# A change to a kernel

A Trainium2 kernel in raw Bass. Each change is traced through the code before it is run; then its result is given, and at the end why.

## The inputs

From the reference program:

~~~python
D_MODEL = 1024
BATCH = 1
SEQ = 512
DEPTH = 1
DEC_BATCH = 8
DEC_SEQ = 4
PAST_LEN = 4096
PAGE_SIZE = 128
MIX_WIDTH = 2 * D_MODEL
SSD_WIDTH = MIX_WIDTH // 2
SSD_HEAD_DIM = 64
SSD_HEADS = SSD_WIDTH // SSD_HEAD_DIM
SSD_GROUPS = 2
SSD_STATE = 64
SSD_CHUNK = 128
SSD_CONV_DIM = SSD_WIDTH + 2 * SSD_GROUPS * SSD_STATE
LRU_WIDTH = MIX_WIDTH - SSD_WIDTH
LRU_BLOCKS = 16
LRU_BLOCK_DIM = LRU_WIDTH // LRU_BLOCKS
LRU_C = 8.0
CONV_W = 4
IN_PROJ_DIM = SSD_WIDTH + SSD_CONV_DIM + SSD_HEADS + 2 * LRU_WIDTH
PEER_HEADS = 8
PEER_KEYS = 128
PEER_EXPERTS = PEER_KEYS * PEER_KEYS
PEER_TOPK = 16
PEER_QDIM = 256
PEER_HALF = PEER_QDIM // 2
PEER_BLOCK = 256
PLE_DIM = 256
EPS = 1e-6
kernel_name = 'hymba_ssd_rglru_peer_step'
~~~

The reference program's inputs, by name, type and shape:

~~~text
x_prompt: float32 [1, 512, 1024]
x_sample: float32 [8, 4, 1024]
state_ssd: float32 [1, 8, 16, 64, 64]
state_ssd_conv: float32 [1, 8, 3, 1280]
state_lru: float32 [1, 8, 1024]
state_lru_conv: float32 [1, 8, 3, 1024]
p_prompt: float32 [1, 1, 512, 256]
p_sample: float32 [1, 8, 4, 256]
norm_mix: float32 [1, 1024]
w_in: float32 [1, 1024, 4368]
conv_ssd_w: float32 [1, 4, 1280]
conv_ssd_b: float32 [1, 1280]
dt_bias: float32 [1, 16]
a_log: float32 [1, 16]
d_skip: float32 [1, 16]
norm_ssd: float32 [1, 1024]
conv_lru_w: float32 [1, 4, 1024]
conv_lru_b: float32 [1, 1024]
w_rgate: float32 [1, 16, 64, 64]
b_rgate: float32 [1, 1024]
w_igate: float32 [1, 16, 64, 64]
b_igate: float32 [1, 1024]
lru_lambda: float32 [1, 1024]
norm_lru: float32 [1, 1024]
w_out: float32 [1, 2048, 1024]
norm_ffn: float32 [1, 1024]
peer_wq: float32 [1, 1024, 2048]
peer_keys: float32 [1, 8, 2, 128, 128]
peer_u: float32 [1, 16384, 1024]
peer_v: float32 [1, 16384, 1024]
norm_ple_gate: float32 [1, 1024]
w_ple_gate: float32 [1, 1024, 1024]
w_ple_proj: float32 [1, 256, 1024]
norm_ple_out: float32 [1, 1024]
norm_final: float32 [1024]
~~~

## The kernel

This version passes the check below. Parts that the changes do not touch are left out, as marked.

~~~python
import concourse.bass as bass
from concourse import mybir
from contextlib import ExitStack
F32 = mybir.dt.float32
F32R = mybir.dt.float32r
BF16 = mybir.dt.bfloat16
U32 = mybir.dt.uint32
ALU = mybir.AluOpType
ACT = mybir.ActivationFunctionType
AX = mybir.AxisListType
ds = bass.ds
P = 128
D = 1024
ND = D // P
NP = 512
NB, LB = 8, 4
T = NP + NB * LB
HT = T // 2
CW = 4
NH, HD, NS, NG = 16, 64, 64, 2
HG = NH // NG
NC = NP // P
NXS = (D + 2 * NG * NS) // P
NXC = NXS + ND
PADP = CW - 1 + NP
PADT = PADP + NB * (CW - 1 + LB)
NCV = PADT - (CW - 1)
EPS = 1e-6
PH, PK, TK = 8, 128, 16
# ... lines 30 to 37 stand in the diff
NGB = DT // GTK
NU = DT // 4
NCD = 80
GCOL = NDB * 64 + TK
IDC = 160
XL0, GA0, ZZ0, XB0, OL0, OS0 = 1, 9, 17, 25, 35, 43
NW = OS0 + ND
# ... lines 45 to 50 left out
for _name, _n in [("norm_mix", ND), ("conv_w", CW * NXC), ("conv_b", NXC), ("norm_ssd", ND), ("b_r", ND),
# ... lines 52 to 68 left out
class Shared:
    def __init__(self, nc, ctx):
        self.nc, self.ctx, self.named = nc, ctx, {}
        base = (nc.sbuf_base + 63) // 64 * 64
        (self.h, self.ident, self.ones, self.par, self.epsc), self.free = plan(
            nc, base, ("h", [P, ND, T], F32), ("ident", [P, P], F32), ("ones", [P, P], F32),
            ("par", [P, NCOL], F32), ("epsc", [P, 1], F32))
        self.free = (self.free + 63) // 64 * 64
        self.PS = ctx.enter_context(nc.psum_tensor("PS", [P, 8, 512], F32))
# ... lines 78 to 81 left out
    def pair(self, s, m=P):
        return self.PS[0:m, 2 * s:2 * s + 2, 0:HT]
# ... lines 84 to 86 left out
    def norm_act(self, a, r, src, sq, rstd, ready=None, more=0):
        S = self.sem
        for k in range(ND):
            if r * ND + k >= 2:
                a.wait_ge(S("sq_free"), r * ND + k - 1)
            if ready:
                a.wait_ge(S(ready), more + k + 1)
            a.activation(sq[:, k % 2, :], src[:, k, :], ACT.Square).then_inc(S("sq_ready"), 1)
        a.wait_ge(S("sq_free"), (r + 1) * ND)
        if r >= 1:
            a.wait_ge(S("normed"), r * ND)
        a.activation(halves(rstd[:, :]), self.pair(3), ACT.Sqrt, scale=1.0 / D, bias=self.epsc[:, 0:1]
                     ).then_inc(S("root"), 1)
    def norm_pe(self, pe, r, sq):
        S = self.sem
        for k in range(ND):
            pe.wait_ge(S("sq_ready"), r * ND + k + 1)
            for q in range(2):
                m = pe.matmul(self.pair(3)[:, q, :], self.ones[:, :], sq[:, k % 2, q * HT:(q + 1) * HT],
                              start=(k == 0), stop=(k == ND - 1))
            m.then_inc(S("sq_free"), 1)
    def norm_dve(self, v, r, src, dst, g, rstd):
        S = self.sem
        v.wait_ge(S("root"), r + 1)
# ... lines 111 to 117 left out
        self.S, self.uw, self.vn = sh.sem, uw, vn
# ... lines 119 to 138 left out
def mixer(nc, sh, ring, x, wm, par, head, w_rg, w_ig, conv_in, s0, lru0, ssd_p, ssd_s, conv_o, lru_o):
    S, PS, pair, col = sh.sem, sh.PS, sh.pair, sh.col
    h, ident, ones, epsc, par_sb = sh.h, sh.ident, sh.ones, sh.epsc, sh.par
    SL = ND * T * 4
    def at(name, offset, shape, dt=F32):
        return nc.alloc_sbuf_tensor_at(name, shape, dt, offset=offset)
    def after(offset, size):
        return offset + (size + 63) // 64 * 64
    (xl, gg, sq, cin, cout, mask, mask2, TM, nacm, lv, lo_), A2 = plan(
        nc, sh.free, ("xl", [P, ND, T], F32), ("gg", [P, ND, T], F32), ("sq", [P, 2, T], F32),
        ("cin", [P, NXC, NB, CW - 1], F32), ("cout", [P, NXC, 27], F32), ("mask", [P, P], F32),
# ... lines 150 to 158 left out
    A6 = A5 + NXS * T * 4
    A7 = after(A6, 4 * PADT * 4)
# ... lines 161 to 165 left out
    xn = at("xn", A2 + SL, [P, ND, T])
    xhi = at("xhi", A2, [P, ND, T], F32R)
    xlo = at("xlo", A2 + SL, [P, ND, T], F32R)
    ylh = at("ylh", sh.free, [P, ND, T], F32R)
    yll = at("yll", sh.free + SL, [P, ND, T], F32R)
    ig = at("ig", AT, [P, ND, T])
    av = at("av", AT + SL, [P, 4, T])
    th = at("th", AT + SL + SL // 2, [P, 4, T])
    rg = at("rg", A5, [P, ND, T])
    dtw = at("dtw", A5, [NH, 6, T])
    smask = at("smask", A5 + 6 * T * 4, [NH, T])
    wr = at("wr", A4, [P, ND, P])
    wi = at("wi", A4 + 4096, [P, ND, P])
    dts, acs, eacs, wts = [at(nm, A4 + 8192 + q * T * 4, [NH, T]) for q, nm in
                           enumerate(("dts", "acs", "eacs", "wts"))]
    sz = at("sz", A4, [P, ND, T])
    xs = at("xs", A5, [P, NXS, T])
    xpad = at("xpad", A6, [P, 2, PADT])
    ctmp = at("ctmp", A6 + (2 * PADT * 4 + 31) // 32 * 32, [P, 2, PADT])
# ... lines 185 to 190 left out
    L = [at("L0", LA, [P, NH, P]), at("L1", LA + 8192, [P, NH, P]),
         at("L2", A2, [P, NH, P]), at("L3", A2 + 8192, [P, NH, P])]
    s0s = at("s0s", LA, [P, HG, NB, HD])
# ... lines 194 to 198 left out
    assert _ <= AT
    sq8 = at("sq8", A2, [P, ND, T])
    sq8l = at("sq8l", AT + SL, [P, ND, T])
# ... lines 202 to 207 stand in the diff
    eacd = nc.dram_tensor("eacd", [NC, NH, P], F32, kind="Internal").ap()
    acss = nc.dram_tensor("acss", [NH, 32], F32, kind="Internal").ap()
    eacss = nc.dram_tensor("eacss", [NH, 32], F32, kind="Internal").ap()
# ... lines 211 to 216 left out
    def sync(sp):
# ... lines 218 to 220 left out
            sp.dma_start(Wr[:, n % 2, :, :], wm[n, :, :, :]).then_inc(S("wf%d" % (n % 2)), 16)
        def spread(dst, src, parts, sem):
            sp.dma_start(dst, src.partition_broadcast(parts)).then_inc(S(sem), 16)
# ... lines 224 to 230 stand in the diff
        load(0)
        load(1)
# ... lines 233 to 235 left out
        for n in range(2, NW):
# ... lines 237 to 243 left out
            if n == 12:
                sp.wait_ge(S("spa"), 9)
                for dst, dss, src in ((acsd, acss, acs), (eacd, eacss, eacs)):
# ... lines 247 to 249 left out
            if n == 31:
                sp.wait_ge(S("root"), 2)
# ... lines 252 to 258 left out
                    spread(ces[g * 64:g * 64 + 64, :, :].rearrange("p j l -> p (j l)"),
                           eacss[g * HG:(g + 1) * HG, :].rearrange("j l -> (j l)"), 64, "abs")
# ... lines 261 to 273 stand in the diff
                sp.wait_ge(S("ymm"), 2)
                spread_e(3)
# ... lines 276 to 280 left out
        sp.wait_ge(S("mm"), OS0 + 5)
# ... lines 282 to 286 left out
    def pool(g):
        k = S("const")
        g.memset(ones[:, :], 1.0).then_inc(k, 1)
# ... lines 290 to 336 left out
        def tails(i):
            s = i % 2
            g.wait_ge(S("evac"), 3 * (i + 1))
            g.tensor_copy(cout[:, chan(i), 0:3], xpad[:, s, NP:PADP]).then_inc(S("cout_s"), 1)
            g.tensor_copy(cout[:, chan(i), 3:27].rearrange("p (b t) -> p b t", b=NB),
                          xpad[:, s, PADP:PADT].rearrange("p (b t) -> p b t", b=NB)[:, :, LB:LB + CW - 1]
                          ).then_inc(S("cout_s"), 1)
# ... lines 344 to 346 left out
        for i in range(NXC):
            tails(i)
            if i + 2 < NXC:
# ... lines 350 to 354 left out
        g.wait_ge(S("act_c"), 2 * NXC)
# ... lines 356 to 359 left out
    def tensor(pe):
        def pair_free(n):
# ... lines 362 to 364 left out
            elif i is not None:
# ... lines 366 to 370 left out
            elif n < OS0:
                pe.wait_ge(S("ole"), n - OL0 + 1)
            else:
                pe.wait_ge(S("ose"), 2 * (n - OS0 + 1))
        def tile(n):
            s = n % 2
            m = NH if n == 0 else P
            b_hi, b_lo = (xhi, xlo) if n < OL0 else (ylh, yll) if n < OS0 else (yh, yl)
# ... lines 379 to 381 left out
            for k in range(ND):
# ... lines 383 to 386 left out
                if n == OS0:
                    pe.wait_ge(S("sll"), ND + k + 1)
                for w_sb, x_sb, first, last in ((Whi, b_hi, k == 0, False), (Whi, b_lo, False, False),
                                                (Wlo, b_hi, False, k == ND - 1)):
                    for q in range(2):
                        r = pe.matmul(pair(s, m)[:, q, :], w_sb[:, s, k, 0:m], x_sb[:, k, q * HT:(q + 1) * HT],
                                      start=first, stop=last)
            r.then_inc(S("mm"), 1)
        def lru_gate(m):
            pe.wait_ge(S("act_c"), 2 * (m + 1))
# ... lines 397 to 399 left out
            for w_sb, b in ((wr, 2), (wi, 3)):
                for q in range(2):
                    r = pe.matmul(pair(b)[:, q, :], w_sb[:, m, :], xl[:, m, q * HT:(q + 1) * HT],
# ... lines 403 to 415 left out
        def sums(r, k, src):
            pe.wait_ge(S("sq_ready"), r * ND + k + 1)
            for q in range(2):
                m = pe.matmul(pair(3)[:, q, :], ones[:, :], src[:, q * HT:(q + 1) * HT],
                              start=(k == 0), stop=(k == ND - 1))
            m.then_inc(S("sq_free"), 1)
        def b_tokens():
            pe.wait_ge(S("act_c"), 2 * (ND + 1))
# ... lines 424 to 427 left out
        def cb():
            pe.wait_ge(S("act_c"), 2 * (ND + 2))
# ... lines 430 to 437 left out
        def sample_cb():
            pe.wait_ge(S("bcz"), 4)
            pe.wait_ge(S("root"), 2)
            pe.matmul(PS[0:64, 6, 0:32], BZ[:, :], xs[:, 9, NP:T], start=True, stop=True)
            pe.transpose(PS[0:64, 6, P:2 * P], BZ[:, :], ident[:, :]).then_inc(S("cbp"), 1)
        def xs_tokens(c):
            pe.wait_ge(S("act_c"), 2 * NXC)
# ... lines 445 to 460 left out
        def outputs(c):
# ... lines 462 to 469 left out
            for hd in range(NH):
# ... lines 471 to 474 left out
                if c >= 1:
                    r = slice(g * 64, g * 64 + 64)
                    m = pe.matmul(out, ST[r, (c - 1) % 2, j * HD:(j + 1) * HD], ce[r, c % 2, j, :],
# ... lines 478 to 516 left out
        sh.norm_pe(pe, 0, sq)
        for n in range(NW):
# ... lines 519 to 523 left out
            if n == 26:
                for k in range(ND):
                    sums(1, k, sq8l[:, k, :])
# ... lines 527 to 546 left out
            if OS0 <= n < OS0 + 4:
                sample_state(2 * (n - OS0))
                sample_state(2 * (n - OS0) + 1)
            if n == OS0:
                pe.wait_ge(S("sad"), 5)
# ... lines 552 to 564 stand in the diff
            a.wait_ge(S("wf%d" % s), 16 * (n // 2 + 1))
            if n >= 2:
                a.wait_ge(S("mm"), n - 1)
            a.copy(Whi[:, s, :, :], Wr[:, s, :, :]).then_inc(S("whi"), 1)
        def conv_in_(i, n):
# ... lines 570 to 573 left out
            if i >= 2:
                a.wait_ge(S("cv"), 3 * (i - 1))
                a.wait_ge(S("cout_s"), 2 * (i - 1))
            pr = PS[:, 2 * (n % 2):2 * (n % 2) + 2, :]
            a.copy(xpad[:, s, CW - 1:CW - 1 + HT], pr[:, 0, 0:HT]).then_inc(S("evac"), 1)
            a.copy(xpad[:, s, CW - 1 + HT:PADP], pr[:, 1, 0:NP - HT]).then_inc(S("evac"), 1)
            a.copy(xpad[:, s, PADP:PADT].rearrange("p (b t) -> p b t", b=NB)[:, :, CW - 1:],
                   pr[:, 1, NP - HT:HT].rearrange("p (b t) -> p b t", b=NB)).then_inc(S("evac"), 1)
            a.wait_ge(S("evac"), 3 * (i + 1))
            a.wait_ge(S("pad_prep"), i + 1)
            if i >= 2:
                a.wait_ge(S("act_c"), 2 * (i - 1))
            a.activation(ctmp[:, s, 0:NCV], xpad[:, s, 0:NCV], ACT.Identity, scale=col("conv_w", chan(i)),
                         bias=col("conv_b", chan(i))).then_inc(S("cv0"), 1)
        def conv_out(i):
# ... lines 589 to 594 left out
            a.activation(dst[:, 0:NP], ctmp[:, s, 0:NP], func).then_inc(S("act_c"), 1)
            a.activation(dst[:, NP:T].rearrange("p (b t) -> p b t", b=NB),
                         ctmp[:, s, PADP:PADT].rearrange("p (b t) -> p b t", b=NB)[:, :, 0:LB], func
                         ).then_inc(S("act_c"), 1)
        def sigmoids(m):
            a.wait_ge(S("rg_mm"), m + 1)
            a.activation(halves(rg[:, m, :]), pair(2), ACT.Sigmoid, bias=col("b_r", m)).then_inc(S("sig"), 1)
            a.activation(halves(ig[:, m, :]), pair(3), ACT.Sigmoid, bias=col("b_i", m)).then_inc(S("sig"), 1)
# ... lines 603 to 613 left out
        def root(m):
            a.wait_ge(S("l1ma"), 2 * (m + 1))
            a.activation(th[:, m % 4, :], th[:, m % 4, :], ACT.Sqrt).then_inc(S("lroot"), 1)
        def square(r, k, dst, src):
            a.activation(dst, src, ACT.Square).then_inc(S("sq_ready"), 1)
        def norm_root(r, dst):
            a.wait_ge(S("sq_free"), (r + 1) * ND)
            a.activation(halves(dst), pair(3), ACT.Sqrt, scale=1.0 / D, bias=epsc[:, 0:1]).then_inc(S("root"), 1)
# ... lines 622 to 628 left out
        for k in range(ND):
            a.wait_ge(S("x_in%d" % (k // 4)), 32)
            if k >= 2:
                a.wait_ge(S("sq_free"), k - 1)
            square(0, k, sq[:, k % 2, :], h[:, k, :])
# ... lines 634 to 639 left out
        for n in range(1, NW + 1):
            p = n - 1
            i = conv_of(p)
            if i is not None:
# ... lines 644 to 648 left out
            if GA0 <= p < ZZ0:
                a.wait_ge(S("mm"), p + 1)
                a.copy(halves(gg[:, p - GA0, :]), pair(p % 2)).then_inc(S("gze"), 1)
            if ZZ0 <= p < XB0:
# ... lines 653 to 656 left out
                a.copy(halves(sz[:, p - ZZ0, :]), pair(p % 2)).then_inc(S("gze"), 1)
# ... lines 658 to 688 left out
            if n == 16:
                a.preload_act_table(ACT.Sqrt)
                for m in range(4):
                    root(m)
                a.preload_act_table(ACT.Sigmoid)
            if n == 18:
                a.preload_act_table(ACT.Gelu_apprx_tanh)
                for q in range(2):
                    a.wait_ge(S("gze"), ND)
                    a.activation(gg[:, 4 * q:4 * q + 4, :], gg[:, 4 * q:4 * q + 4, :], ACT.Gelu_apprx_tanh
# ... lines 699 to 712 left out
            if n == 21:
                a.preload_act_table(ACT.Sqrt)
                for m in range(4, ND):
                    root(m)
# ... lines 717 to 758 left out
            if n == 42:
# ... lines 760 to 762 left out
                a.activation(sq8[:, :, NP:T], xs[:, 0:ND, NP:T], ACT.Square).then_inc(S("sq_ready"), ND)
# ... lines 764 to 768 left out
                    ring.hi(a, m)
            if n >= OS0 + 2:
# ... lines 771 to 780 stand in the diff
        w = S("spv")
        def lo(n):
# ... lines 783 to 786 left out
        def conv(i):
            s = i % 2
            v.wait_ge(S("cv0"), i + 1)
            for k in range(1, CW):
                if k > 1:
                    v.wait_ge(S("cv"), 3 * i + k - 1)
                v.scalar_tensor_tensor(out=ctmp[:, s, 0:NCV], in0=xpad[:, s, k:k + NCV],
                                       scalar=col("conv_w", k * NXC + chan(i)), in1=ctmp[:, s, 0:NCV],
                                       op0=ALU.mult, op1=ALU.add).then_inc(S("cv"), 1)
# ... lines 796 to 801 left out
        def one_minus(m):
# ... lines 803 to 807 left out
            v.scalar_tensor_tensor(out=th[:, q, :], in0=rg[:, m, :], scalar=1.0, in1=th[:, q, :], op0=ALU.add,
                                   op1=ALU.mult).then_inc(S("l1ma"), 1)
        def scan_in(m0):
# ... lines 811 to 818 left out
            v.tensor_tensor(ig[:, m0:m0 + 4, NP:T:LB], ig[:, m0:m0 + 4, NP:T:LB], lt[:, :, :], ALU.add
                            ).then_inc(u, 1)
            v.memset(av[:, :, NP:T:LB], 0.0).then_inc(u, 1)
        def scan(m):
            v.wait_ge(S("lsi"), m // 4 * 7 + 7)
            v.tensor_tensor_scan(out=rg[:, m, :], data0=av[:, m % 4, :], data1=ig[:, m, :], initial=0.0,
                                 op0=ALU.mult, op1=ALU.add).then_inc(S("scan"), 1)
# ... lines 826 to 859 left out
        def state_add(c):
# ... lines 861 to 865 left out
            else:
# ... lines 867 to 870 left out
                                ).then_inc(S("stu"), 1)
                v.wait_ge(S("stu"), 2 * c)
# ... lines 873 to 879 stand in the diff
                            xs[:, 9:10, chunk(c)].broadcast_to([P, HG, P]), ALU.mult).then_inc(S("cem"), 1)
        def y_add(c):
            v.wait_ge(S("ymm"), c + 1)
            v.wait_ge(S("szs"), 2)
            for b in range(2):
                for t in range(4 * b, 4 * b + 4):
                    m = v.scalar_tensor_tensor(out=xs[:, t, chunk(c)], in0=xs[:, t, chunk(c)], scalar=col("d_skip", t),
                                               in1=PS[:, 4 + b, (t % 4) * P:(t % 4 + 1) * P], op0=ALU.mult, op1=ALU.add)
# ... lines 888 to 892 left out
        def lru_add(d):
# ... lines 894 to 896 left out
            v.tensor_tensor(hs, hs, pair(n % 2), ALU.add).then_inc(S("ole"), 1)
        def ssd_add(d):
            n = OS0 + d
# ... lines 900 to 903 left out
            v.tensor_tensor(halves(tmp[:, :]), pair(n % 2), halves(rstdB[:, :]), ALU.mult).then_inc(S("ose"), 1)
            v.wait_ge(S("ose"), 2 * d + 1)
            v.wait_ge(S("ole"), d + 1)
            v.tensor_tensor(h[:, d, :], h[:, d, :], tmp[:, :], ALU.add).then_inc(S("ose"), 1)
        def recip(r, buf):
            v.wait_ge(S("root"), r + 1)
            v.reciprocal(buf, buf).then_inc(S("rst"), 1)
        def ssd_lo(k, part):
            t = slice(0, NP) if part == 0 else slice(NP, T)
            if part == 0:
                v.wait_ge(S("shl"), 2 * k + 2)
            else:
                v.wait_ge(S("shl"), 2 * ND + k + 1)
# ... lines 917 to 922 stand in the diff
                            ALU.add).then_inc(S("s0d"), 1)
        v.wait_ge(S("par_in"), 16)
# ... lines 925 to 934 left out
        for n in range(1, NW + 1):
            p = n - 1
            i = conv_of(p)
            if i is not None:
# ... lines 939 to 952 left out
            if OL0 <= p < OS0:
# ... lines 954 to 956 left out
            if n == 1:
                v.wait_ge(S("small_in"), 48)
                v.wait_ge(S("mm"), 1)
                v.tensor_scalar(halves(dts[:, :]), pair(0, NH), hv[:, 0:1], None, ALU.add).then_inc(S("dt_v"), 1)
            if n == 3:
                bufs = (lambda q: dtw[:, q, :], lambda q: lv[:, q, :])
                v.wait_ge(S("spa"), 5)
                for b in bufs:
                    v.tensor_scalar(b(1), b(0), 1.0, None, ALU.add).then_inc(w, 1)
# ... lines 966 to 979 left out
            if n == 5:
# ... lines 981 to 986 left out
                for b in bufs:
                    v.tensor_tensor(b(5), b(5), b(4), ALU.add).then_inc(w, 1)
# ... lines 989 to 991 left out
                v.scalar_tensor_tensor(out=dts[:, :], in0=dts[:, :], scalar=0.0, in1=dtw[:, 5, :], op0=ALU.max,
                                       op1=ALU.add).then_inc(w, 1)
                v.tensor_tensor(lv[:, 5, :], lv[:, 5, :], lv[:, 6, :], ALU.add).then_inc(w, 1)
# ... lines 995 to 999 left out
                v.tensor_tensor_scan(out=acs[:, :], data0=smask[:, :], data1=dtw[:, 4, :], initial=0.0, op0=ALU.mult,
                                     op1=ALU.add).then_inc(w, 1)
# ... lines 1002 to 1008 left out
            if n == 8:
# ... lines 1010 to 1013 left out
                for q, src in enumerate((acs, dts, wts)):
# ... lines 1015 to 1043 left out
            if n == 29:
                v.wait_ge(S("zc"), 3)
                v.wait_ge(S("act_c"), 2 * (ND + 2))
# ... lines 1047 to 1088 left out
            if n == 41:
# ... lines 1090 to 1098 left out
                v.tensor_tensor(t4, t4, PS[:, 4:6, 0:P].rearrange("p g (j l) -> p g j l", j=4), ALU.add
                                ).then_inc(S("sad"), 1)
            if n == 42:
                v.wait_ge(S("ymm"), NC + 2)
                v.wait_ge(S("sad"), 3)
                v.tensor_tensor(t4, t4, PS[:, 7, 0:256].rearrange("p (j g l) -> p g j l", j=4, g=NG), ALU.add
# ... lines 1105 to 1107 left out
                for part in range(2):
                    for k in range(ND):
                        ssd_lo(k, part)
# ... lines 1111 to 1117 left out
            if n == OS0 + 1:
                recip(2, rstdB[:, :])
                v.sem_inc(S("normed"), ND)
            if OS0 < n <= OS0 + 4:
                sample_add(2 * (n - OS0 - 1))
# ... lines 1123 to 1131 stand in the diff
    S, PS, pair, h, ident = sh.sem, sh.PS, sh.pair, sh.h, sh.ident
    def after_mixer(e):
        for name, n in (("mm", NW), ("ose", 2 * ND), ("out_s", 16 * 3), ("sp_out", 16), ("root", 4)):
            e.wait_ge(S(name), n)
    (gd, dots, coef, idxU, xtok, Xh, Xl), R0 = plan(
        nc, sh.free, ("gd", [P, IDC], F32), ("dots", [P, IDC], F32), ("coef", [P, IDC], F32), ("idxU", [P, IDC], U32),
# ... lines 1138 to 1162 left out
        ("Hh", [P, 2, 4, DT], F32R), ("Hl", [P, 2, 4, DT], F32R))
    Gq = [Gq0, nc.alloc_sbuf_tensor_at("Gq1", [P, NGB, 8 * GTK], F32, offset=sh.free + 4 * 640 + 4 * D + 4 * ND * T)]
    gates = nc.dram_tensor("gates", [NGB, P, PK, GTK], F32, kind="Internal").ap()
# ... lines 1166 to 1174 stand in the diff
    def u_of(m):
        return UITEM.index(m) if m in UITEM else None
    def head_at(n, at):
        return HEAD_AT.index(n - at) if n - at in HEAD_AT else None
    def units_upto(n):
# ... lines 1180 to 1186 stand in the diff
                return r0 + max(0, n - n0) * (r1 - r0) // (n1 - n0)
        return 2 * IDC
    def rows(n):
        return range(rows_upto(n - 1), rows_upto(n))
    def sync(sp):
# ... lines 1192 to 1209 left out
        for m in range(4, NALL + 8):
            n = m - 8
            if n >= 0 and u_of(n) is not None:
# ... lines 1213 to 1219 left out
            if m < NALL:
                ring.load(sp, m)
            if n == GEND:
# ... lines 1223 to 1227 left out
            g = m - 7 - VI
# ... lines 1229 to 1233 left out
    def pool(p):
# ... lines 1235 to 1242 left out
        for r in range(2 * IDC):
            if r % 80 == 0 and r < IDC:
                p.wait_ge(S("idx"), r // 80 + 1)
            need(p, "sdt", r - 3)
            p.indirect_dma_start(out=ug[:, r % 4, :], out_offset=None, in_=un if r < IDC else vn,
                                 in_offset=bass.IndirectOffsetOnAxis(ap=idxU[:, r % IDC:r % IDC + 1], axis=0)
                                 ).then_inc(S("gt%d" % (r % 4)), 16)
    def tensor(pe):
        pe.wait_ge(S("s0d"), 1 + NB)
        pe.wait_ge(S("keys_in"), 16)
        def q_item(m, i):
# ... lines 1254 to 1256 left out
            for k in range(ND):
# ... lines 1258 to 1260 left out
                for w_sb, x_sb, first, last in ((Rh, Xh, k == 0, False), (Rh, Xl, False, False),
                                                (Rl, Xh, False, k == ND - 1)):
                    for f in range(2):
                        r = pe.matmul(pair(1)[:, f, :], w_sb[:, q, w], x_sb[:, k, f * HT:(f + 1) * HT],
# ... lines 1265 to 1277 left out
        def v_item(m):
            q, g = m % 4, m - VI
# ... lines 1280 to 1291 left out
        def token_rows():
            pe.wait_ge(S("root"), 4)
# ... lines 1294 to 1314 left out
        def turns():
            pe.wait_ge(S("sx"), 2)
# ... lines 1317 to 1330 left out
        for n in range(NIT):
            if u_of(n) is None:
# ... lines 1333 to 1337 left out
            if head_at(n, 3) is not None:
                scores(head_at(n, 3))
            if n == TURN:
# ... lines 1341 to 1345 left out
        for n in range(NIT, NALL):
            if n == NALL - 1:
                pe.wait_ge(S("sdt"), 2 * IDC)
            v_item(n)
        pe.wait_ge(S("add"), 1)
# ... lines 1351 to 1353 left out
    def scalar(a):
        a.wait_ge(S("sq_free"), 4 * ND)
        a.activation(halves(rstd[:, :]), pair(3), ACT.Sqrt, scale=1.0 / D, bias=sh.epsc[:, 0:1]).then_inc(S("root"), 1)
        a.preload_act_table(ACT.Gelu_apprx_tanh)
        def q_out(n, i):
            a.wait_ge(S("wmm"), n + 1)
            need(a, "scm", i - 1)
            a.copy(halves(qT[:, i % 2, :]), pair(1)).then_inc(S("qev"), 1)
        def u_out(n, g):
            a.wait_ge(S("wmm"), n + 1)
            need(a, "as%d" % (g % 4), 16 * (g // 4))
            a.activation(Ab[:, g % 4, :], PS[:, g % 2, 0:DT], ACT.Gelu_apprx_tanh).then_inc(S("glu"), 1)
# ... lines 1366 to 1394 left out
                   PS[:, 2 + j % 2, :].rearrange("p (t i) -> p t i", t=4)).then_inc(S("gev"), 1)
        def h_hi(i):
# ... lines 1397 to 1402 stand in the diff
            a.activation(tu[:, 4, :], tu[:, 4, :], ACT.Exp).then_inc(S("cf"), 1)
            a.preload_act_table(ACT.Gelu_apprx_tanh)
# ... lines 1405 to 1408 left out
        for n in range(NIT):
            if u_of(n) is None:
# ... lines 1411 to 1414 left out
            if n == 1:
                for s, dst in enumerate((xtok, xtokS)):
# ... lines 1417 to 1419 left out
            if head_at(n, 4) is not None:
                score_out(head_at(n, 4))
            if n in (LOOK[0] + 1, LOOK[1] + 1):
                exps(LOOK.index(n - 1))
            if n == TURN + 1:
                for b in range(NDB - 1):
                    turn_out(b)
            for j in units(n + 1):
# ... lines 1428 to 1433 stand in the diff
            if n + 4 < NALL:
                ring.hi(a, n + 4)
# ... lines 1436 to 1444 stand in the diff
        v.wait_ge(S("rst"), 4)
        def x_lo(k):
# ... lines 1447 to 1456 left out
        ntc = [0]
        def one():
            ntc[0] += 1
            return 1
        def topk(hd, part):
# ... lines 1462 to 1466 left out
            if part == 0:
# ... lines 1468 to 1470 left out
                v.wait_ge(tc, ntc[0])
                for b, c in sets:
                    v.max_index(i16[:, b, c, 0:8], m16[:, b, c, 0:8], src(b, c)).then_inc(tc, one())
            elif part == 1:
                for b, c in sets:
                    v.match_replace(tr[:, b, c, :], m16[:, b, c, 0:8], src(b, c), LOW).then_inc(tc, one())
            elif part == 2:
                v.wait_ge(tc, ntc[0])
                v.sem_inc(S("tkd"), 1)
                for b, c in sets:
                    v.max(m16[:, b, c, 8:16], tr[:, b, c, :]).then_inc(tc, one())
                v.wait_ge(tc, ntc[0])
                for b, c in sets:
                    v.max_index(i16[:, b, c, 8:16], m16[:, b, c, 8:16], tr[:, b, c, :]).then_inc(tc, one())
            elif part == 3:
                a_, b_ = m16[:, 0:nb, 0, :], m16[:, 0:nb, 1, :]
                v.tensor_tensor(cand[:, 0:nb, 0:16], a_[:, :, 0:1].broadcast_to([P, nb, 16]), b_, ALU.add).then_inc(tc, one())
                v.tensor_tensor(cand[:, 0:nb, 16:72].rearrange("p b (x y) -> p b x y", x=7),
                                    a_[:, :, 1:8].unsqueeze(3).broadcast_to([P, nb, 7, 8]),
                                    b_[:, :, 0:8].unsqueeze(2).broadcast_to([P, nb, 7, 8]), ALU.add).then_inc(tc, one())
                v.tensor_tensor(cand[:, 0:nb, 72:80], a_[:, :, 8:16], b_[:, :, 0:1].broadcast_to([P, nb, 8]),
                                    ALU.add).then_inc(tc, one())
                v.wait_ge(tc, ntc[0])
                for b in range(nb):
                    v.max(b16[:, b, 0:8], cand[:, b, :]).then_inc(tc, one())
                v.wait_ge(tc, ntc[0])
                for b in range(nb):
                    v.max_index(p16[:, b, 0:8], b16[:, b, 0:8], cand[:, b, :]).then_inc(tc, one())
            elif part == 4:
                for b in range(nb):
                    v.match_replace(crep[:, b, :], b16[:, b, 0:8], cand[:, b, :], LOW).then_inc(tc, one())
                v.wait_ge(tc, ntc[0])
                for b in range(nb):
                    v.max(b16[:, b, 8:16], crep[:, b, :]).then_inc(tc, one())
            else:
                v.wait_ge(tc, ntc[0])
                for b in range(nb):
                    v.max_index(p16[:, b, 8:16], b16[:, b, 8:16], crep[:, b, :]).then_inc(tc, one())
                v.wait_ge(tc, ntc[0])
# ... lines 1510 to 1519 left out
        def decode(g):
            v.wait_ge(tc, ntc[0])
# ... lines 1522 to 1526 left out
            v.wait_ge(tc, ntc[0])
            v.sem_inc(S("smx"), 1)
            v.tensor_scalar(tu_u[:, 0, :], pos[:, :], 3, None, ALU.logical_shift_right).then_inc(tc, one())
            v.tensor_scalar(tu_u[:, 1, :], pos[:, :], 7, None, ALU.bitwise_and).then_inc(tc, one())
            v.wait_ge(tc, ntc[0])
            v.tensor_copy(tu[:, 0:2, :], tu_u[:, :, :]).then_inc(tc, one())
            v.wait_ge(tc, ntc[0])
            t, u = tu[:, 0, :], tu[:, 1, :]
            v.scalar_tensor_tensor(out=tu[:, 2, :], in0=t, scalar=9.0, in1=u, op0=ALU.is_equal, op1=ALU.mult).then_inc(tc, one())
            v.tensor_scalar(tu[:, 3, :], t, -1.0, 0.0, ALU.add, ALU.max).then_inc(tc, one())
            v.wait_ge(tc, ntc[0])
            v.tensor_tensor(ab[:, 0, :], tu[:, 3, :], tu[:, 2, :], ALU.add).then_inc(tc, one())
            v.tensor_tensor(tu[:, 1, :], u, tu[:, 2, :], ALU.subtract).then_inc(tc, one())
            v.tensor_scalar(tu[:, 0, :], t, 1.0, 8.0, ALU.is_equal, ALU.mult).then_inc(tc, one())
            v.wait_ge(tc, ntc[0])
            v.tensor_tensor(ab[:, 1, :], tu[:, 0, :], tu[:, 1, :], ALU.add).then_inc(tc, one())
            v.wait_ge(tc, ntc[0])
        def tree(e, out):
            for m in (8, 4, 2):
                v.tensor_tensor(e[:, :, 0:m, :], e[:, :, 0:m, :], e[:, :, m:2 * m, :], ALU.add).then_inc(tc, one())
                v.wait_ge(tc, ntc[0])
            v.tensor_tensor(out, e[:, :, 0, :], e[:, :, 1, :], ALU.add).then_inc(tc, one())
        def lookup(g, b):
            v.wait_ge(tc, ntc[0])
            if b < NDB:
                v.tensor_tensor(E[:, :, :, :], ab[:, :, 64 * b:64 * b + 64].unsqueeze(2).broadcast_to([P, 2, TK, 64]),
                                    iotaX[:, :, :].unsqueeze(1).broadcast_to([P, 2, TK, 64]), ALU.is_equal).then_inc(tc, one())
                v.wait_ge(tc, ntc[0])
                e4 = E[:, :, :, :].rearrange("p q x (k h) -> p (q x) k h", h=4)
                v.tensor_tensor(e4, e4, itop[:, b, :, :, :].rearrange("p q x h -> p (q x) h").unsqueeze(2)
                                    .broadcast_to([P, 2 * TK, TK, 4]), ALU.mult).then_inc(tc, one())
                v.wait_ge(tc, ntc[0])
                tree(E, ij0[:, :, 0:64] if b == 0 else gs[:, b - 1, 0:2, 64 * g:64 * g + 64])
            else:
                e = E[:, :, :, 0:TK]
                v.tensor_tensor(e, ab[:, :, NDB * 64:].unsqueeze(2).broadcast_to([P, 2, TK, TK]),
                                    iotaX[:, :, 0:TK].unsqueeze(1).broadcast_to([P, 2, TK, TK]), ALU.is_equal).then_inc(tc, one())
                v.wait_ge(tc, ntc[0])
                v.tensor_tensor(e, e, itopS[:, :, :].unsqueeze(3).broadcast_to([P, 2, TK, TK]), ALU.mult).then_inc(tc, one())
                v.wait_ge(tc, ntc[0])
                tree(e, ij0[:, :, 64:80])
                v.wait_ge(tc, ntc[0])
                v.scalar_tensor_tensor(out=idxU[:, 80 * g:80 * g + 80], in0=ij0[:, 0, :], scalar=float(PK),
                                           in1=ij0[:, 1, :], op0=ALU.mult, op1=ALU.add).then_inc(tc, one())
        def softmax(g):
            v.wait_ge(S("cf"), g + 1)
            sm = tu[:, 4, :]
            v.tensor_reduce(gm[:, 0, 0:16].rearrange("p (b h) -> p b h", b=NDB),
                                std(sm).rearrange("p b k h -> p b h k"), AX.X, ALU.add).then_inc(tc, one())
            v.tensor_reduce(gm[:, 0, 16:17], sm[:, NDB * 64:], AX.X, ALU.add).then_inc(tc, one())
            v.wait_ge(tc, ntc[0])
            v.reciprocal(gm[:, 1, :], gm[:, 0, :]).then_inc(tc, one())
            v.wait_ge(tc, ntc[0])
            rc = gm[:, 1, 0:16].rearrange("p (b h) -> p b h", b=NDB).unsqueeze(2).broadcast_to([P, NDB, TK, 4])
            v.tensor_tensor(gs[:, :, 2, 64 * g:64 * g + 64].rearrange("p b (k h) -> p b k h", h=4),
                                std(sm)[:, 1:, :, :], rc[:, 1:, :, :], ALU.mult).then_inc(tc, one())
            v.tensor_tensor(gd[:, 80 * g:80 * g + 64].rearrange("p (k h) -> p k h", h=4),
                                sm[:, 0:64].rearrange("p (k h) -> p k h", h=4),
                                gm[:, 1, 0:4].unsqueeze(1).broadcast_to([P, TK, 4]), ALU.mult).then_inc(tc, one())
# ... lines 1586 to 1592 stand in the diff
                t = 4 * j + u
                m = v.tensor_scalar(Aoh[:, j % 4, u, :], iota[:, :], ijg[:, 0, t:t + 1],
                                    ijg[:, 2, t:t + 1], ALU.is_equal, ALU.mult)
# ... lines 1596 to 1612 left out
        def row(r):
            q, c = r % 4, r % IDC
            own = c % 80 < 64
            v.wait_ge(S("gt%d" % q), 16 * (r // 4 + 1))
            if r < IDC:
                v.tensor_tensor_reduce(ug[:, q, :], ug[:, q, :], (xtok if own else xtokS)[:, :], 1.0, 0.0, ALU.mult,
                                       ALU.add, dots[:, c:c + 1]).then_inc(S("sdt"), 1)
            else:
                y = yacc if own else yaccS
                v.wait_ge(S("sdt"), r)
                v.scalar_tensor_tensor(out=y[:, :], in0=ug[:, q, :], scalar=coef[:, c:c + 1],
                                       in1=y[:, :], op0=ALU.mult, op1=ALU.add).then_inc(S("sdt"), 1)
        v.wait_ge(S("cst"), 4)
# ... lines 1626 to 1644 stand in the diff
                v.tensor_copy(ug[:, 0, :].rearrange("p (k q t) -> p k q t", k=ND, q=4),
                              xf[:, :, NP:T].unsqueeze(2).broadcast_to([P, ND, 4, 32])).then_inc(S("x4"), 1)
            if n == 3:
                v.tensor_reduce(fold[:, :], ident[:, :].rearrange("p (q t) -> p t q", q=4), AX.X, ALU.add
# ... lines 1649 to 1657 left out
            g = n - VI
# ... lines 1659 to 1666 left out
            for r in rows(n):
                if r == IDC:
                    v.wait_ge(S("cf"), 3)
                    v.tensor_tensor(coef[:, :], coef[:, :], gd[:, :], ALU.mult).then_inc(S("cf"), 1)
                    v.wait_ge(S("cf"), 4)
                row(r)
        for d in range(ND):
            v.wait_ge(S("fin"), d + 1)
            v.tensor_tensor(h[:, d, 0:NP], h[:, d, 0:NP], PS[:, d, :], ALU.add).then_inc(S("add"), 1)
        v.wait_ge(S("fin"), ND + 1)
        v.tensor_tensor(h[:, :, NP:T], h[:, :, NP:T], PS[:, 0, 0:256].rearrange("p (k t) -> p k t", k=ND), ALU.add
                        ).then_inc(S("fo"), ND)
    return sync, pool, tensor, scalar, vector
def closing(nc, sh, pT, w_ple, y):
    S, pair, h = sh.sem, sh.pair, sh.h
    (hn, mv, pe_in, W, gbuf, sq, rstd), end = plan(
# ... lines 1683 to 1688 left out
    def need(e, name, i, by, k):
        e.wait_ge(S(name), k if i is None else i * by + k)
# ... lines 1691 to 1699 left out
    def products(pe, s, out, k0, n):
        for k in range(k0, k0 + n):
            pe.wait_ge(S("clo"), k - ND + 1 if k >= ND else KP + k + 1)
            for w_sb, x_sb, first, last in ((Whi, xhi, k == k0, False), (Whi, xlo, False, False),
                                            (Wlo, xhi, False, k == k0 + n - 1)):
                for q in range(2):
                    m = pe.matmul(out[:, q, :], w_sb[:, s, k, :], x_sb[:, k, q * HT:(q + 1) * HT],
# ... lines 1707 to 1725 left out
    def tensor(pe):
        sh.norm_pe(pe, 4, sq)
        with pe.Fori(0, ND // 2) as i:
            for s in range(2):
                pe.wait_ge(S("cwlo"), i * 2 + (s + 1))
                pe.wait_ge(S("plg"), i * 2 + (s + 1))
                products(pe, s, pair(s), 0, ND)
                pe.wait_ge(S("plp"), i * 2 + (s + 1))
                products(pe, s, pair(2 + s), ND, KP).then_inc(S("plm"), 1)
        pe.wait_ge(S("plp"), ND + 2)
        sh.norm_pe(pe, 5, sq)
        sh.norm_pe(pe, 6, sq)
    def scalar(a):
        a.wait_ge(S("fo"), ND)
        sh.norm_act(a, 4, h, sq, rstd)
        a.sem_inc(S("plg"), 2)
# ... lines 1742 to 1750 left out
        def gate(i, s, n):
            need(a, "plm", i, 2, n + 1)
            need(a, "plp", i, 2, n + 1)
            a.activation(halves(gbuf[:, s, :]), pair(s), ACT.Sigmoid).then_inc(S("plg"), 1)
# ... lines 1755 to 1760 left out
        sh.norm_act(a, 5, mv, sq, rstd, "plp", 2)
        sh.norm_act(a, 6, h, sq, rstd, "res")
    def vector(v):
        v.wait_ge(S("fo"), ND)
        sh.norm_dve(v, 4, h, hn, "norm_plg", rstd)
        v.sem_inc(S("plp"), 2)
        for s in range(2):
            split_lo(v, None, s, s)
        for n, k in enumerate([ND, ND + 1] + list(range(ND))):
# ... lines 1770 to 1772 left out
        def gated(i, s, n):
# ... lines 1774 to 1776 left out
            v.tensor_tensor(dst, halves(gbuf[:, s, :]), pair(2 + s), ALU.mult).then_inc(S("plp"), 1)
# ... lines 1778 to 1784 left out
        for k in range(ND):
            v.wait_ge(S("normed"), 5 * ND + k + 1)
            v.tensor_tensor(h[:, k, :], h[:, k, :], mv[:, k, :], ALU.add).then_inc(S("res"), 1)
# ... lines 1788 to 1885 left out
~~~

## The check

Each version is built for the chip and then run in the instruction-level simulator with its race detector on. The run must end, and the outputs must be finite and agree with the reference within bounds. A version can fail by a data race, a semaphore race, a deadlock, NaN or inf, wrong values, a read of memory that it has not written, or a refusal by the build. The simulator fills memory that was never written with NaN and refuses most reads of bytes that still belong to an earlier tile.

## Change 1, to the kernel above

~~~diff
--- before.py
+++ after.py
@@ -30,8 +30,8 @@
 NDB = NC
 DT = NP - P
 NIT = 2 * PH + PK
-HEAD_AT = [0, 6, 12, 18, 34, 40, 46, 52]
-LOOK = [29, 63]
+HEAD_AT = [0, 4, 8, 12, 24, 28, 32, 36]
+LOOK = [21, 45]
 QITEM = [n + 2 * s for n in HEAD_AT for s in range(2)]
 UITEM = [m for m in range(NIT) if m not in QITEM]
 GTK = 32
@@ -202,6 +202,7 @@
     ce = at("ce", A6, [P, 2, HG, P])
     tmp = at("tmp", A6, [P, T])
     rstdB = at("rstdB", A6 + 2 * T * 4, [P, T])
+    sqa = at("sqa", A6 + T * 4, [P, T])
     yh = at("yh", A4, [P, ND, T], F32R)
     yl = at("yl", A5, [P, ND, T], F32R)
     acsd = nc.dram_tensor("acsd", [NC, NH, P], F32, kind="Internal").ap()
@@ -224,7 +225,7 @@
         def spread_e(c):
             for g in range(NG):
                 spread(ce[g * 64:g * 64 + 64, c % 2, :, :].rearrange("p j l -> p (j l)"),
-                       eacd[c, g * HG:(g + 1) * HG, :].rearrange("j l -> (j l)"), 64, "ce%d" % (c // 3))
+                       eacd[c, g * HG:(g + 1) * HG, :].rearrange("j l -> (j l)"), 64, "ce%d" % (c // 2))
         for q in range(4):
             sp.dma_start(h[:, 2 * q:2 * q + 2, :], x[:, 2 * q:2 * q + 2, :]).then_inc(S("x_in%d" % (q // 2)), 16)
         sp.dma_start(par_sb[:, :], par).then_inc(S("par_in"), 16)
@@ -261,13 +262,13 @@
                 sp.wait_ge(S("loo"), 4)
                 sp.dma_start(lru_o, lo_[:, :, :]).then_inc(S("out_s"), 16)
             if n == 38:
+                sp.wait_ge(S("act_c"), 2 * NXC)
+                sp.wait_ge(S("cout_s"), 2 * NXC)
+                spread_e(1)
                 sp.wait_ge(S("mm"), OL0)
                 for c in range(2, 4):
                     spread(L[c][:, :, :].rearrange("p h l -> p (h l)"), acsd[c, :, :].rearrange("h l -> (h l)"), P,
                            "ab%d" % (c // 2))
-                sp.wait_ge(S("act_c"), 2 * NXC)
-                sp.wait_ge(S("cout_s"), 2 * NXC)
-                spread_e(1)
                 spread_e(2)
                 sp.dma_start(conv_o, cout[:, :, :]).then_inc(S("out_s"), 16)
             if n == 41:
@@ -552,13 +553,15 @@
                 pe.wait_ge(S("shl"), 3 * ND)
                 for k in range(ND):
                     sums(2, k, sq8[:, k, :])
-            if n >= OS0 + 2:
-                d = n - OS0 - 2
-                if d == 0:
-                    pe.wait_ge(S("root"), 3)
-                sums(3, d, sq[:, d % 2, :])
-        for d in range(ND - 2, ND):
-            sums(3, d, sq[:, d % 2, :])
+        pe.wait_ge(S("root"), 3)
+        pe.wait_ge(S("sqa"), ND - 2)
+        for q in range(2):
+            m = pe.matmul(pair(3)[:, q, :], ones[:, :], sqa[:, q * HT:(q + 1) * HT], start=True, stop=False)
+        pe.wait_ge(S("sq_ready"), 4 * ND)
+        for q in range(2):
+            m = pe.matmul(pair(3)[:, q, :], ones[:, :], sq[:, (ND - 1) % 2, q * HT:(q + 1) * HT], start=False,
+                          stop=True)
+        m.then_inc(S("sq_free"), ND)
     def scalar(a):
         def hi(n):
             s = n % 2
@@ -771,10 +774,10 @@
                 d = n - OS0 - 2
                 a.wait_ge(S("ose"), 2 * (d + 1))
                 if d >= 2:
-                    a.wait_ge(S("sq_free"), 3 * ND + d - 1)
+                    a.wait_ge(S("sqa"), max(1, d - 2))
                 square(3, d, sq[:, d % 2, :], h[:, d, :])
         a.wait_ge(S("ose"), 2 * ND)
-        a.wait_ge(S("sq_free"), 4 * ND - 2)
+        a.wait_ge(S("sqa"), ND - 3)
         square(3, ND - 1, sq[:, (ND - 1) % 2, :], h[:, ND - 1, :])
         ring.hi(a, 3)
     def vector(v):
@@ -873,7 +876,7 @@
                 v.wait_ge(S("stm"), c + 1)
                 v.tensor_tensor(st(c), s3, new, ALU.add).then_inc(S("stu"), 1)
         def carry(c):
-            v.wait_ge(S("ce%d" % (c // 3)), 64 if c < 3 else 32)
+            v.wait_ge(S("ce%d" % (c // 2)), 32 if c < 3 else 64)
             v.tensor_copy(dec[:, c, :], ce[:, c % 2, :, P - 1:P].rearrange("p j a -> p (j a)")).then_inc(S("cem"), 1)
             v.wait_ge(S("cem"), 2 * c - 1)
             v.tensor_tensor(ce[:, c % 2, :, :], ce[:, c % 2, :, :],
@@ -917,6 +920,12 @@
                 v.wait_ge(S("sq_ready"), 3 * ND)
             v.scalar_tensor_tensor(out=yl[:, k, t], in0=xs[:, k, t], scalar=col("norm_ssd", k),
                                    in1=yh[:, k, t].bitcast(F32), op0=ALU.mult, op1=ALU.subtract).then_inc(S("sll"), 1)
+        def square_add(d):
+            v.wait_ge(S("sq_ready"), 3 * ND + d + 1)
+            if d >= 2:
+                v.wait_ge(S("sqa"), d - 1)
+            v.tensor_tensor(sqa[:, :], sq[:, 0, :] if d == 1 else sqa[:, :], sq[:, d % 2, :], ALU.add
+                            ).then_inc(S("sqa"), 1)
         def sample_add(b):
             v.wait_ge(S("stm"), NC + b + 1)
             v.tensor_tensor(s0s[:, :, b, :], s0s[:, :, b, :], PS[:, 4 + b % 2, :].rearrange("p (j d) -> p j d", j=HG),
@@ -1123,9 +1132,12 @@
                 sample_add(2 * (n - OS0 - 1) + 1)
             if n >= OS0 + 1:
                 ssd_add(n - OS0 - 1)
+                if n >= OS0 + 4:
+                    square_add(n - OS0 - 3)
             if n == NW - 1:
                 for m in range(3):
                     ring.lo(v, m)
+        square_add(ND - 2)
         ring.lo(v, 3)
     return sync, pool, tensor, scalar, vector
 def experts(nc, sh, ring, keys, vn, un):
@@ -1166,9 +1178,9 @@
     acts = nc.dram_tensor("acts", [PK, P, DT], F32, kind="Internal").ap()
     VI = NIT
     NALL = NIT + PK
-    TURN = 77
-    G0 = 79
-    GEND = 139
+    TURN = 51
+    G0 = 53
+    GEND = 131
     def need(e, name, v):
         if v > 0:
             e.wait_ge(S(name), v)
@@ -1180,7 +1192,7 @@
         return min(NU, max(0, (NU * (n - G0 + 1) + GEND - G0) // (GEND - G0 + 1)))
     def units(n):
         return range(units_upto(n - 1), units_upto(n))
-    ROWS = [(46, 0), (78, 36), (VI - 1, 146), (NALL - 5, 2 * IDC)]
+    ROWS = [(25, 0), (53, 30), (GEND, 156), (VI - 1, 180), (NALL - 5, 2 * IDC)]
     def rows_upto(n):
         for (n0, r0), (n1, r1) in zip(ROWS, ROWS[1:]):
             if n <= n1:
@@ -1397,6 +1409,10 @@
             a.wait_ge(S("hfd"), i + 1)
             need(a, "wmm", VI + 4 * (i - 1) if i >= 2 else 0)
             a.copy(Hh[:, i % 2, :, :], Aq[:, i % 3, :, :]).then_inc(S("hhi"), 1)
+        def sparse_act(n):
+            if rows_upto(n) >= IDC > rows_upto(n - 1):
+                a.wait_ge(S("sdt"), IDC)
+                a.activation(coef[:, :], dots[:, :], ACT.Gelu_apprx_tanh).then_inc(S("cf"), 1)
         def exps(g):
             a.preload_act_table(ACT.Exp)
             a.wait_ge(S("smx"), g + 1)
@@ -1428,6 +1444,7 @@
                 one_hot_act(j)
             for j in units(n):
                 gate_out(j)
+            sparse_act(n)
             if n == NIT - 1:
                 h_hi(0)
         for n in range(NIT, NALL):
@@ -1436,9 +1453,7 @@
             g = n - VI
             if g % 4 == 1 and g // 4 + 1 < PK // 4:
                 h_hi(g // 4 + 1)
-            if rows_upto(n) >= IDC > rows_upto(n - 1):
-                a.wait_ge(S("sdt"), IDC)
-                a.activation(coef[:, :], dots[:, :], ACT.Gelu_apprx_tanh).then_inc(S("cf"), 1)
+            sparse_act(n)
     def vector(v):
         v.wait_ge(S("root"), 4)
         v.reciprocal(rstd[:, :], rstd[:, :]).then_inc(S("rst"), 1)
@@ -1586,7 +1601,6 @@
             v.tensor_scalar(gd[:, 80 * g + 64:80 * g + 80], sm[:, NDB * 64:], gm[:, 1, 16:17], None, ALU.mult).then_inc(tc, one())
             v.wait_ge(tc, ntc[0])
             v.sem_inc(S("idx"), 1)
-            v.sem_inc(S("sx"), 1)
         def one_hot_a(j):
             need(v, "gmm", j - 3)
             for u in range(3):
@@ -1626,19 +1640,23 @@
         for n in range(NALL):
             if n + 4 < NALL:
                 ring.lo(v, n + 4)
-            for part in range(6):
-                if head_at(n, 5 + part) is not None:
-                    topk(head_at(n, 5 + part), part)
+            for part, at in enumerate((5, 5, 6, 7, 7, 8)):
+                if head_at(n, at) is not None:
+                    topk(head_at(n, at), part)
             for g in range(2):
                 step = n - LOOK[g]
                 if step == 0:
                     decode(g)
-                if 1 <= step < 9 and step % 2 == 1:
-                    lookup(g, step // 2)
-                if step == 8:
+                if step == 1:
+                    lookup(g, 0)
                     lookup(g, NDB)
-                if step == 9:
+                if step == 2:
                     softmax(g)
+                if 3 <= step < 6:
+                    lookup(g, step - 2)
+                if step == 5:
+                    v.wait_ge(tc, ntc[0])
+                    v.sem_inc(S("sx"), 1)
             if n == 0:
                 v.wait_ge(S("out_s"), 16 * 3)
                 v.wait_ge(S("normed"), 4 * ND)
~~~

### Trace

1. The diff, hunk by hunk.
   - HEAD_AT and LOOK: head positions 0,4,8,12,24,28,32,36 and lookups at 21, 45; QITEM and UITEM follow.
   - `sqa` at A6 + T*4, [P, T].
   - `spread_e` semaphore becomes `ce%d` with c // 2; `carry` waits change to match.
   - n == 38 on sync: `spread_e(1)` moves ahead of the `mm` wait and the L spreads.
   - PE: the per-d `sums(3, ...)` calls give way to one product on `sqa` and one on `sq[:, 1]`.
   - ACT squares wait on `sqa`; DVE gains `square_add`.
   - experts: TURN 51, G0 53, GEND 131, ROWS, `sparse_act`, `sx` increment, topk parts and lookup schedule.

2. QITEM with HEAD_AT: n and n+2 give 0,2,4,6,8,10,12,14,24,26,28,30,32,34,36,38. All 16 are distinct. NIT = 16+128 = 144, so UITEM has 128 entries. The old list 0,2,6,8,12,14,... was also distinct. `i` for q_item is presumably QITEM.index, and the order is monotone: it holds.

3. `sqa` placement. T = 512+32 = 544, T*4 = 2176 bytes. `tmp` covers A6..A6+2176, `sqa` A6+2176..4352, `rstdB` A6+4352..6528. These abut without overlap. `ce` covers A6 with 2*8*128*4 = 8192 bytes, so `sqa` lies on `ce`. The first write of `sqa` is `square_add(1)` at n = OS0+4 = 47. PE's readers of `ce` are the `outputs(c)` matmuls. At n == 42 DVE waits `ymm` NC+2, which follows all outputs. `tmp` and `rstdB` sit on the same bytes under the same wait. DVE itself made that wait, so PE reads are ordered. `xpad` and `ctmp` lie in A6 too; ACT and DVE are done with them for the same reason as for `tmp`.

4. `ce` semaphores. c=0,1 use ce0; c=2,3 use ce1. Each spread_e gives 2 x 16 = 32. Before, ce0 held c=0,1,2 and `carry` for c 1 and 2 waited 64. Is `carry` called for c = 1..3?
   - c=1: ce0 >= 32 if c < 3.
   - c=2: ce1 >= 32.
   - c=3: ce1 >= 64.
   Is 32 on ce0 right for c=1? If `spread_e(0)` also ran, ce0 would total 64. Old wait: ce0 >= 64 for c=1 and 2, with printed calls `spread_e(1)` and `spread_e(2)` at n == 38 and `spread_e(3)` at n == 41. Old ce0 from c=1,2 totals 64, which both waits demand, so c=0 is not spread: chunk 0 has no prior state, and the PE uses `ce` only for `c >= 1`. Now ce0 = 32 in total from c=1, ce1 = 32 then 64. The values match.

5. ce1 waits: could `spread_e(3)` increments meet the c=2 wait at 32? `spread_e(3)` writes slot 1 and needs c=1's outputs: `sp.wait_ge(S("ymm"), 2)`. PE's ymm 2 means outputs(1) done. Is carry(2) known to have passed its wait at 32 before `spread_e(3)` issues? The sync engine waits only `ymm` 2 in the printed lines. Carry(2) may come after. Then ce1 could reach 32 with 16 from c=2's one DMA and 16 from c=3's, as the Trainium skill's DMA page on two DMAs sharing a semaphore warns. Old code: ce0 for c=1,2 both complete at 64, ce1 only c=3 at 32, so every wait was for the total. That design looks deliberate. Does anything order c=2's completion before `spread_e(3)`? Lines 263-275 show `if n == 41:` followed directly by `sp.wait_ge(S("ymm"), 2)` and `spread_e(3)`, no ce wait. The hunk ends at this text: `if n == 41:` is its last context line, and the ymm wait follows it in the kernel.

6. Can outputs(1) finish without c=2's data having landed? outputs(1) needs `cem` from carry(1), which now waits only ce0 >= 32, so c=2 is not implied. Under the old code carry(1) waited for 64, which covered c=2. Other chains: `load` for n 39..41 on sync waits on DVE's progress, `wlo`. DVE order matters: where is carry(2) relative to things that outputs(1) or the loads of n=39..41 need? DVE is in order, and carry(2) may be issued before the `lo` splits that some mm needs. The ring has two slots, so load(41) into slot 1 needs the hi and lo copies of 39 done. DVE lo(39) falls near loop n = 38 or 37. PE outputs(1) is at n = 37. The carry calls are in left-out lines 1047-1088. If carry(2) came before the DVE instruction that gates `ymm` 2 (state_add(0), for example), the wait at 32 would be passed.

7. The slot dependence helps the placing. carry(2) writes `ce` slot 0, whose landing does not depend on ymm 2. outputs(1) needs ST slot (0) from state_add(0), and L and cb. PE outputs(1) may be later than DVE's carry(2), which runs ahead only by placement in left-out lines. `v.wait_ge(S("cem"), 2 * c - 1)` for c=2 is 3: cem counts 2 per carry with none for c=0, consistent with step 4. Whether outputs(1) waits beyond cem 2 is left out. On the printed lines nothing establishes the order, and the reads of partial counts are of the kind a semaphore race detector flags.

8. Moved `spread_e(1)`: it writes `ce` slot 1 over A6 `xpad`/`ctmp` after act_c and cout_s, both still ahead of it. The L spreads keep `mm` OL0. carry(1) no longer waits for slot 0's c=2 load, harmless in itself since the slots differ.

9. Squares. Old count of `sq_ready` for r=3 is unchanged: 8 more from 3*ND.
   - d=0, 1 squares write sq[0], sq[1]; `square_add(1)` waits sq_ready 26, writes sqa = sq0+sq1, sqa=1.
   - d=2 square waits sqa >= max(1,0) = 1; d=3 waits 1: sq[1] was read by add(1). d=4 waits 2: add(2) read sq[0]. d=6 waits 4. d=7 waits ND-3 = 5: add(5) read sq[1]. Correct.
   - add(d) waits sqa >= d-1, its predecessor. Six adds, d=1..6. PE waits ND-2 = 6 and reads d=7 from slot 1.
   In the loop n runs to NW = 51, adding d = 1..4 at n=47..50 and d=5 at n=51; the trailing call adds 6. Deadlock check: add(1) at DVE n=47 needs squares 0,1, at ACT n = OS0+2, OS0+3, needing ose up to 4, done at n=45. Add(4) at n=50 needs square 4 at ACT n=49, which needs sqa 2 and ose 10, from n=48. No cycle. ACT's first square of sq overwrites earlier sq users as before.
   `sq_free` gets ND at the end, from 3*ND to 4*ND. PE pair(3) start after root 3: ordered. pair(3) is banks 6 and 7, both flagged by their own start.

10. experts. TURN: `turns()` waits `sx` 2, now incremented at step 5, n=50, after lookups of b=1..3, before TURN=51. Head 7 topk parts end at 36+8 = 44 < LOOK 45; heads 3 end 20 < 21. Topk part pairs (5,5),(7,7): part 1 follows part 0; match_replace reads m16 after the `v.wait_ge(tc, ntc[0])` inside part 0. Part 3 at 7 after part 2 at 6, part 4 at 7: reads b16 after part 3's wait; max_index and match_replace are both readers. Part 3 needs m16 8:16, whose wait occurs within part 2.
   softmax at step 2 reads `cf` g+1; exps at LOOK+1 on ACT after `smx`. Lookups 1..3 afterwards write gs rows 0:2; softmax writes row 2. softmax ends with `idx`, after lookup(0) and lookup(NDB) at step 1: idxU is written first. `cf` is 3 only after exps 2 (n=46); rows reach IDC = 160 past GEND 131, so after 2. `ug[:,0]` use at n==0 precedes rows; gathers need idx 1 at n=23, rows start after 25. Row 80 needs idx 2 at 47; at 47 rows is 22*30//28 = 23. Closed.
   ROWS: at GEND 156, then 24 over 12 up to 143: IDC crossed near n=133, inside NIT, so `sparse_act` in the first loop fires once. ACT waits sdt 160; DVE row 160 waits cf 3 afterwards. If 160 is hit at n=133 exactly, (2*24)//12 = 4, rows_upto = 160, and r=160 comes at 134. Fine.

11. Weighing: the ce1 regrouping is the one change where a wait at 32 can be met by increments of two transfers in flight, and no printed line orders c=2's landing before `spread_e(3)`. The left-out placement of carry(2) could close it. The rest closes. The forecast is a semaphore race on ce1, held with moderate confidence.

Verdict before the run: it fails with a semaphore race (chance of passing: 50 in 100).

### Result

The version passed the check. It also gave the right result on a Trainium2 chip.

## Why change 1 passed

A near version deadlocked:

~~~text
DeadlockException: Deadlock detected!
simulate(): machine quiescent with 6 timeline(s) still parked — deadlock:
  Core 0: DVE waits for an instruction of its own.
  The program has branches, so an instruction said to be still to come may never run.
  Core 0: DVE is stuck at I-20564 (TensorTensor, kernel.py:1686): cf (Sem231) is 2 and must be >= 3. DVE I-20564 (TensorTensor, kernel.py:1686) would add 1, but DVE is stuck at it.
[cut]
~~~

From that version to this one:

~~~diff
--- before.py
+++ after.py
@@ -1179,6 +1179,6 @@
     VI = NIT
     NALL = NIT + PK
-    TURN = 55
-    G0 = 57
+    TURN = 51
+    G0 = 53
     GEND = 131
     def need(e, name, v):
@@ -1193,5 +1193,5 @@
     def units(n):
         return range(units_upto(n - 1), units_upto(n))
-    ROWS = [(26, 0), (55, 20), (GEND, 152), (VI - 1, 178), (NALL - 5, 2 * IDC)]
+    ROWS = [(25, 0), (53, 30), (GEND, 156), (VI - 1, 180), (NALL - 5, 2 * IDC)]
     def rows_upto(n):
         for (n0, r0), (n1, r1) in zip(ROWS, ROWS[1:]):
@@ -1410,4 +1410,8 @@
             need(a, "wmm", VI + 4 * (i - 1) if i >= 2 else 0)
             a.copy(Hh[:, i % 2, :, :], Aq[:, i % 3, :, :]).then_inc(S("hhi"), 1)
+        def sparse_act(n):
+            if rows_upto(n) >= IDC > rows_upto(n - 1):
+                a.wait_ge(S("sdt"), IDC)
+                a.activation(coef[:, :], dots[:, :], ACT.Gelu_apprx_tanh).then_inc(S("cf"), 1)
         def exps(g):
             a.preload_act_table(ACT.Exp)
@@ -1441,4 +1445,5 @@
             for j in units(n):
                 gate_out(j)
+            sparse_act(n)
             if n == NIT - 1:
                 h_hi(0)
@@ -1449,7 +1454,5 @@
             if g % 4 == 1 and g // 4 + 1 < PK // 4:
                 h_hi(g // 4 + 1)
-            if rows_upto(n) >= IDC > rows_upto(n - 1):
-                a.wait_ge(S("sdt"), IDC)
-                a.activation(coef[:, :], dots[:, :], ACT.Gelu_apprx_tanh).then_inc(S("cf"), 1)
+            sparse_act(n)
     def vector(v):
         v.wait_ge(S("root"), 4)
@@ -1647,11 +1650,10 @@
                 if step == 1:
                     lookup(g, 0)
+                    lookup(g, NDB)
                 if step == 2:
-                    lookup(g, NDB)
-                if step == 3:
                     softmax(g)
-                if 4 <= step < 9 and step % 2 == 0:
-                    lookup(g, step // 2 - 1)
-                if step == 9:
+                if 3 <= step < 6:
+                    lookup(g, step - 2)
+                if step == 5:
                     v.wait_ge(tc, ntc[0])
                     v.sem_inc(S("sx"), 1)
~~~

The easiest place to break was the hand-over of `coef` when the rows turn from the dot products to the sums. In `vector`, row `r == IDC` first runs `v.wait_ge(S("cf"), 3)`. The two `exps` calls give `cf` 2, and the third increment comes only from ACT's GELU on `dots`.

In the near version that GELU stood only in the loop `for n in range(NIT, NALL)`, under `rows_upto(n) >= IDC > rows_upto(n - 1)`. With its `(GEND, 152), (VI - 1, 178)`, `rows_upto(135)` is 152 + 4*26//12 = 160, and `NIT` is 144. The crossing fell in the first loop, so the condition was never true in the second and ACT never issued the GELU. DVE reached row 160 at n = 136. The message fits: `cf (Sem231) is 2 and must be >= 3`, with only the stuck DVE instruction left to add 1.

Here the crossing is at n = 133 (156 + 2*24//12 = 160). `sparse_act(n)` stands in both loops, so it fires once, at 133. It waits for `sdt` 160, which DVE's rows through that item supply, and DVE needs `cf` 3 only at n = 134. The rule comes from the code and the message. In the kernel before the change the crossing lay at n = 153, inside the second loop, which protected it there.

The trace in hindsight. Steps 5 to 7 produced the wrong forecast. Step 5 asked whether 16 from `spread_e(2)` and 16 from `spread_e(3)` could meet `v.wait_ge(S("ce%d" % (c // 2)), 32 if c < 3 else 64)`. The DMA page makes that a fair question. Step 7 then turned "nothing establishes the order" into a finding, although no printed line showed `carry(2)` waiting after `ymm` 2. The early pass needs a particular order: `outputs(1)` complete, `spread_e(3)` issued, and a transfer of `spread_e(2)` still out. `sp.wait_ge(S("ymm"), 2)` already keeps the third spread back that far, and step 6 itself named ways in which `carry(2)` could come first. The printed code supported an open doubt and no more. The checker, which looks for semaphore races, reported none, and the chip run gave the right result; neither names the ordering line.

Step 10 did trace the real risk correctly: the crossing near n = 133, inside `NIT`, with `sparse_act` firing once. Its words "`cf` is 3 only after exps 2" are loose: `exps` gives 2 and `sparse_act` gives the third.

To carry over. When a change moves a schedule table such as `ROWS`, compute the item at which each threshold is crossed and check that the loop holding the one-time producer covers that item. Treat a shared DMA semaphore as an open doubt until the order that lets a wait pass early has been shown or ruled out.
